# A change to a kernel

A Trainium2 kernel in Tile. Each change is traced through the code before it is run; then its result is given, and at the end why.

## The inputs

From the reference program:

~~~python
D_MODEL = 1024
BATCH = 1
SEQ = 512
DEPTH = 2
ATT_HEADS = 8
ATT_KV_HEADS = 2
HEAD_DIM = 64
IDX_HEADS = 8
IDX_DIM = 64
TOPK_MAX = 256
Q_BLOCK = 128
ROPE_THETA = 10000.0
RWKV_HEADS = 4
RWKV_HEAD = 64
RWKV_DECAY_LORA = 32
RWKV_A_LORA = 32
RWKV_MV_LORA = 32
RWKV_GATE_LORA = 64
RWKV_GN_EPS = 64e-5
GDN_HEADS = 4
GDN_HEAD = 64
GDN_CONV = 4
GDN_CHUNK = 64
D_FF = 2816
NORM_EPS = 1e-6
ATT_W = ATT_HEADS * HEAD_DIM
KV_W = ATT_KV_HEADS * HEAD_DIM
RWKV_W = RWKV_HEADS * RWKV_HEAD
GDN_W = GDN_HEADS * GDN_HEAD
MIX_W = ATT_W + RWKV_W + GDN_W
ATT_SPLITS = (ATT_W, KV_W, KV_W, IDX_HEADS * IDX_DIM, IDX_DIM, IDX_HEADS)
RWKV_SPLITS = (RWKV_W, RWKV_W, RWKV_W, RWKV_DECAY_LORA, RWKV_A_LORA, RWKV_GATE_LORA)
GDN_SPLITS = (GDN_W, GDN_W, GDN_W, GDN_W, GDN_HEADS, GDN_HEADS)
RWKV_IN = sum(RWKV_SPLITS)
GROUP_SPLITS = (sum(ATT_SPLITS), RWKV_IN, sum(GDN_SPLITS))
IN_W = sum(GROUP_SPLITS)
GRID_W = 64
CTX_LEN = 256
N_EVEN = (DEPTH + 1) // 2
N_ODD = DEPTH // 2
def setup_inputs(seed=0):
    out = dict(first_inputs(seed))
    for name, value in second_inputs(seed + 1).items():
        if name != "x":
            out[name + "_2"] = value
    return out
def setup_inputs(seed=0):
    import zlib
    import numpy as np
    out = dict(_drawn_inputs(seed))
    spreads = {}
    factors = {'att_q_norm': 8.0,
     'att_k_norm': 8.0,
     'rwkv_a0': 3.08,
     'rwkv_gn_w': 5.625,
     'rwkv_gn_b': 5.206,
     'rwkv_v0': 8.0,
     'rwkv_v_down': 7.233,
     'rwkv_v_up': 7.099,
     'gdn_o_norm': 4.679,
     'ctx_2': 6.401,
     'ada_b_2': 2.751,
     'norm1_g_2': 2.783,
     'norm2_g_2': 4.311,
     'q_norm_g_2': 8.0,
     'kv_norm_g_2': 8.0,
     'q_gain_2': 8.0,
     'k_gain_2': 8.0}
    for name, (base, spread) in spreads.items():
        noise = np.random.default_rng([zlib.crc32(name.encode()), seed]).standard_normal(out[name].shape)
        drawn = base * np.exp(spread * noise) if base else spread * noise
        out[name] = __import__('jax').numpy.asarray(drawn.astype(out[name].dtype))
    for name, factor in factors.items():
        out[name] = (out[name] * factor).astype(out[name].dtype)
    return out
~~~

## The kernel

This version passes the check below. Parts that the changes do not touch are left out, as marked.

~~~python
from contextlib import ExitStack, contextmanager
import math
import numpy as np
import concourse.bass as bass
import concourse.tile as tile
from concourse import mybir
from concourse._compat import with_exitstack
F32 = mybir.dt.float32
F32R = mybir.dt.float32r
I32 = mybir.dt.int32
BF16 = mybir.dt.bfloat16
AF = mybir.ActivationFunctionType
ALU = mybir.AluOpType
AX = mybir.AxisListType
D = 1024
T = 512
F = 2816
KD = D // 128
NF = F // 128
SL = 1024
EPS = 1e-6
UH = T // 2 + 2
DEC = math.exp(-0.5)
BIG = 1e30
SEL = -3e38
BUFS = {"xs": 16, "x": 8, "w": 4, "c": 17, "a": 17, "g": 12}
BANKS = {"pj": 2, "c": 2, "a": 2, "x": 2}
def _const_table():
# ... lines 29 to 41 left out
    a2 = np.concatenate([np.tile((p2 // 64).astype(f)[:, None] * inv2, 2), np.tile((p2 % 64).astype(f)[:, None] * inv2, 2)], 1).astype(f)
    sg2 = np.tile(np.repeat([-1.0, 1.0], 8), 2).astype(f)
# ... lines 44 to 53 left out
_CT = _const_table()
_CO = {}
# ... lines 56 to 59 left out
_CN = _o
_PF = [("ffn_norm0", 8), ("ffn_norm1", 8), ("mix_norm", 8), ("mu", 7), ("w0", 2), ("a0", 2), ("k_k", 2), ("k_a", 2),
       ("r_k", 2), ("gn_w", 2), ("gn_b", 2), ("v0", 2), ("conv", 24), ("o_norm", 1),
       ("q_norm", 64), ("k_norm", 64), ("a_log", 4), ("dt_bias", 4)]
_PO = {}
# ... lines 65 to 68 left out
_PN = _o
_QF = [("norm1_g0", 8), ("norm1_g1", 8), ("norm2_g0", 8), ("norm2_g1", 8), ("ada_b0", 48), ("ada_b1", 48),
       ("q_norm_g", 3), ("kv_norm_g", 2), ("conv_w", 12), ("q_gain", 96), ("k_gain", 96), ("q0", 1)]
_QO = {}
# ... lines 73 to 76 left out
_QN = _o
def bc(ap, shape):
    return ap.to_broadcast(shape)
class Net:
    def __init__(self, ctx, tc, cst):
        self.ctx, self.tc, self.nc = ctx, tc, tc.nc
        nc = self.nc
        self.xp = ctx.enter_context(tc.tile_pool(name="xp", bufs=1))
        self.sm = ctx.enter_context(tc.tile_pool(name="sm", bufs=2))
        self.fp = ctx.enter_context(tc.tile_pool(name="fp", bufs=1))
        self.wraw = ctx.enter_context(tc.tile_pool(name="wraw", bufs=3))
        self.whi = ctx.enter_context(tc.tile_pool(name="whi", bufs=2))
        self.wlo = ctx.enter_context(tc.tile_pool(name="wlo", bufs=2))
        self.ps = ctx.enter_context(tc.tile_pool(name="ps", bufs=1, space=bass.MemoryType.PSUM))
        self.dr = ctx.enter_context(tc.tile_pool(name="dr", bufs=1, space=bass.MemoryType.DRAM))
        self.cst = self.xp.tile([128, _CN], F32, name="cst")
        self.reset = self.xp.tile([128, T], BF16, name="reset")
# ... lines 94 to 100 left out
    def phase(self):
        self.base += 400000
        self.next = {}
        self.tc.cur_priority = self.base
    @contextmanager
    def stream(self, tag, level):
        old, pri = self.tag, self.tc.cur_priority
        key = (tag, level)
        self.tag, self.tc.cur_priority = tag, self.next.get(key, self.base + int(level * 40000))
        yield
        self.next[key] = self.tc.cur_priority
        self.tag, self.tc.cur_priority = old, pri
    def c(self, name):
        o, n = _CO[name]
        return self.cst[:, o:o + n]
    def f(self, name="f", dt=F32, tag=None):
        tag = tag or self.tag
        return self.fp.tile([128, T], dt, tag=tag, name=name, bufs=BUFS[tag])
    def bank(self, name="bank", tag=None):
        tag = tag or {"w": "pj", "g": "x"}.get(self.tag, self.tag)
        return self.ps.tile([128, 512], F32, tag=tag, name=name, bufs=BANKS[tag])
    def s(self, shape, name, bufs=2):
        return self.sm.tile(shape, F32, tag=f"{self.tag}_{name}", name=name, bufs=bufs)
    def slab(self, src, k, n):
        nc = self.nc
        raw = self.wraw.tile([128, SL], F32, tag="wraw", name="wraw")
        hi = self.whi.tile([128, SL], F32R, tag="whi", name="whi")
        lo = self.wlo.tile([128, SL], F32R, tag="wlo", name="wlo")
        nc.sync.dma_start(out=raw[:, :k * n].rearrange("p (k n) -> p k n", k=k), in_=src)
        nc.scalar.copy(out=hi[:, :k * n], in_=raw[:, :k * n])
        nc.vector.tensor_sub(out=lo[:, :k * n], in0=raw[:, :k * n], in1=hi[:, :k * n].bitcast(F32))
        v = lambda t: t[:, :k * n].rearrange("p (k n) -> p k n", k=k)
        return v(hi), v(lo)
    def mm3(self, out, wh, wl, xh, xl, start, stop):
        mm = self.nc.tensor.matmul
        mm(out, lhsT=wh, rhs=xh, start=start, stop=False)
        mm(out, lhsT=wh, rhs=xl, start=False, stop=False)
        mm(out, lhsT=wl, rhs=xh, start=False, stop=stop)
    def split(self, src, hi, lo):
        self.nc.scalar.copy(out=hi, in_=src)
        self.nc.vector.tensor_sub(out=lo, in0=src, in1=hi.bitcast(F32))
    def rsqrt(self, src, n, eps):
        nc = self.nc
        v, y, t = self.s([128, n], f"rsv{n}"), self.s([128, n], f"rsy{n}"), self.s([128, n], f"rst{n}")
# ... lines 145 to 155 left out
        return y
    def rsqrt3(self, src, n, eps):
        nc = self.nc
        v, y, t = self.s([128, n], f"rsv{n}"), self.s([128, n], f"rsy{n}"), self.s([128, n], f"rst{n}")
        nc.vector.tensor_scalar(out=v, in0=src, scalar1=eps, scalar2=None, op0=ALU.add)
        nc.vector.tensor_scalar(out=y.bitcast(I32), in0=v.bitcast(I32), scalar1=-0.5, scalar2=float(0x5f3759df),
                                op0=ALU.mult, op1=ALU.add)
        for _ in range(3):
            nc.vector.tensor_mul(out=t, in0=y, in1=y)
            nc.vector.scalar_tensor_tensor(out=t, in0=t, scalar=-0.5, in1=v, op0=ALU.mult, op1=ALU.mult)
            nc.vector.scalar_tensor_tensor(out=y, in0=t, scalar=1.5, in1=y, op0=ALU.add, op1=ALU.mult)
        return y
# ... lines 168 to 181 left out
    def rms(self, acc, ones, nt, eps, tag=None, copy=True):
# ... lines 183 to 193 left out
            nc.tensor.matmul(b[:, t * 128:(t + 1) * 128], lhsT=bc(rc[:, t:t + 1], [128, 128]), rhs=self.c("ident"),
                             start=(t == 0), stop=(t == nt - 1))
        if not copy:
            return rc, b
        r = self.xp.tile([128, T], F32, tag="rstd", name="rstd", bufs=1)
        nc.vector.tensor_copy(out=r[:, :nt * 128], in_=b[:, :nt * 128])
        return rc, r
    def sumsq(self, xs, w=T):
        nc = self.nc
        acc = None
        for i, x in enumerate(xs):
            sq = self.f("sq")
            nc.scalar.activation(out=sq[:, :w], in_=x, func=AF.Square)
            if i + 1 == len(xs):
                return [acc, sq]
            if acc is not None:
                nc.vector.tensor_add(out=sq[:, :w], in0=acc[:, :w], in1=sq[:, :w])
            acc = sq
# ... lines 212 to 258 left out
    def down(self, x, hh, hl, w, order, scale, banks=(("a", "a", "x", "x"), ("pj", "pj", "c", "c")), fill=iter(())):
        nc = self.nc
        nk = len(order)
        for half in range(2):
# ... lines 263 to 271 left out
            for d in range(4):
                dd = half * 4 + d
                sc = scale if isinstance(scale, float) else scale[:, dd:dd + 1]
                nc.vector.scalar_tensor_tensor(out=x[dd], in0=pb[d], scalar=sc, in1=x[dd],
                                               op0=ALU.mult, op1=ALU.add)
class Mix:
    def __init__(self, net, l, x, par, w_in, lup, v_down, v_up, w_out, vfirst):
# ... lines 279 to 283 left out
        xd = n.dr.tile([128, KD, T], F32, name=f"xd{l}")
        for k in range(KD):
            nc.sync.dma_start(out=xd[:, k], in_=x[k])
        self.lp = net.xp.tile([128, 256], F32, tag="lp", name="lp")
# ... lines 288 to 293 left out
        def go(part, tag="c", level=0):
            with n.stream(tag, level):
                next(part, None)
# ... lines 297 to 340 left out
    def p(self, name, j=None):
        o, n = _PO[name]
        return self.par[:, o:o + n] if j is None else self.par[:, o + j:o + j + 1]
    def proj_fm(self, c0, n=128):
        with self.n.stream("w", 2):
            wh, wl = self.n.slab(self.w_in[:, c0:c0 + n].rearrange("(k p) n -> p k n", p=128), KD, n)
            b = self.n.bank("pf")
            for k in range(KD):
                self.n.mm3(b[:n], wh[:, k], wl[:, k], self.xh[k], self.xl[k], k == 0, k == KD - 1)
            P = self.n.f("pz")
            self.nc.vector.tensor_mul(out=P[:n], in0=b[:n], in1=self.r[:n])
        return P
    def proj_tm(self, c0, evac, tiles=range(4)):
        with self.n.stream("w", 2):
            bs = [self.n.bank("pt") for _ in range(2)]
            for kh in range(2):
                wh, wl = self.n.slab(self.w_in[kh * 512:(kh + 1) * 512, c0:c0 + 256].rearrange("(k p) n -> p k n", p=128), 4, 256)
                for j, t in enumerate(tiles):
                    o = bs[j // 2][:, (j % 2) * 256:(j % 2 + 1) * 256]
                    for k in range(4):
                        kk = kh * 4 + k
                        ts = slice(t * 128, (t + 1) * 128)
                        mm = self.nc.tensor.matmul
                        s0 = kh == 0 and k == 0 and j % 2 == 0
                        e0 = kh == 1 and k == 3 and (j % 2 == 1 or j == len(tiles) - 1)
                        mm(o, lhsT=self.xh[kk][:, ts], rhs=wh[:, k], start=s0, stop=False)
                        mm(o, lhsT=self.xh[kk][:, ts], rhs=wl[:, k], start=False, stop=False)
                        mm(o, lhsT=self.xl[kk][:, ts], rhs=wh[:, k], start=False, stop=e0)
            for j, t in enumerate(tiles):
                evac(t, bs[j // 2][:, (j % 2) * 256:(j % 2 + 1) * 256])
    def tr(self, out, in_):
        self.nc.tensor.transpose(out, in_, self.n.c("ident")[:in_.shape[0], :in_.shape[0]])
    def misc(self):
        nc, n = self.nc, self.n
        t = self.proj_fm(0, 80)
        b = n.bank("mxt")
        for i in range(4):
            self.tr(b[:, i * 80:(i + 1) * 80], t[:80, i * 128:(i + 1) * 128])
        self.xt = n.xp.tile([128, 4, 80], F32, tag="xt", name="xt")
        nc.scalar.copy(out=self.xt, in_=b[:, :320].rearrange("p (t c) -> p t c", t=4))
    def rope_tables(self, g):
        nc = self.nc
        cd = self.n.c("cosd").rearrange("p (t c) -> p t c", t=4)
        sd = self.n.c("sind").rearrange("p (t c) -> p t c", t=4)
        ab = self.n.f("ropet").rearrange("p (a t c) -> p a t c", a=2, t=4)
        a, b = ab[:, 0], ab[:, 1]
        g3 = g.rearrange("p (o c) -> p o c", o=1)
        nc.gpsimd.tensor_mul(out=a, in0=cd, in1=bc(g3, [128, 4, 64]))
        for h in range(2):
            o, s = slice(h * 32, h * 32 + 32), slice(32 - h * 32, 64 - h * 32)
            nc.gpsimd.tensor_mul(out=b[:, :, o], in0=sd[:, :, o], in1=bc(g3[:, :, s], [128, 4, 32]))
        return a, b
    def rope(self, x, a, b, nh, out):
        nc = self.nc
        x3 = x.rearrange("p (h c) -> p h c", h=nh)
        u3 = self.n.f("rpu", tag="x")[:, :nh * 64].rearrange("p (h c) -> p h c", h=nh)
        w = lambda m: bc(m.rearrange("p (o c) -> p o c", o=1), [128, nh, m.shape[1]])
        for h in range(2):
            o, s = slice(h * 32, h * 32 + 32), slice(32 - h * 32, 64 - h * 32)
            nc.vector.tensor_mul(out=u3[:, :, o], in0=x3[:, :, s], in1=w(b[:, o]))
        nc.gpsimd.tensor_mul(out=out, in0=x3, in1=w(a))
        nc.vector.tensor_add(out=out, in0=out, in1=u3)
    def stack_q(self, x):
# ... lines 404 to 408 left out
        for e in range(2):
            q = self.n.f("qs", F32R)
            src = b[e * 64:(e + 1) * 64]
            nc.scalar.copy(out=q[0:64], in_=src)
            nc.vector.tensor_sub(out=q[64:128], in0=src, in1=q[0:64].bitcast(F32))
            qe.append(q)
        return [qe[h % 2][:, (h // 2) * 128:(h // 2 + 1) * 128] for h in range(8)]
    def proj_q(self, c0, tiles=range(4)):
        qs = {t: self.n.f("qtm") for t in tiles}
        for s in range(2):
            self.proj_tm(c0 + s * 256, lambda t, b: self.nc.scalar.activation(
                out=qs[t][:, s * 256:(s + 1) * 256], in_=b, func=AF.Copy, scale=self.rc[:, t:t + 1]), tiles)
        return qs
    def index_in(self):
# ... lines 423 to 427 left out
        for t in range(4):
            self.rope(self.xt[:, t, 0:64], cd[:, t], sd[:, t], 1, ki2[:, t, 0:1, :])
            nc.gpsimd.tensor_copy(out=ki2[:, t, 1, :], in_=ki2[:, t, 0, :])
        b = n.bank("kiT")
        for t in range(4):
# ... lines 433 to 442 left out
        mk = n.xp.tile([128, 1152], BF16, tag="px", name="msk")
        self.msk = [n.c("cm"), mk[:, 0:256], mk[:, 256:640], mk[:, 640:1152]]
    def index(self, t):
# ... lines 446 to 449 left out
        acc = n.f("acc")
        nc.gpsimd.memset(acc[:, :w - 128], 0.0)
        nc.gpsimd.tensor_copy(out=acc[:, w - 128:w], in_=n.c("cm"))
        for h in range(8):
            b = n.bank("lg")
            nc.tensor.matmul(b[:, :w], lhsT=q[h], rhs=self.kih[:, :w], start=True, stop=False)
            nc.tensor.matmul(b[:, :w], lhsT=q[h], rhs=self.kil[:, :w], start=False, stop=True)
            nc.scalar.activation(out=b[:, :w], in_=b[:, :w], func=AF.Relu, scale=self.wabs[:, t, h:h + 1])
            nc.vector.scalar_tensor_tensor(out=acc[:, :w], in0=b[:, :w], scalar=self.wsgn[:, t, h:h + 1],
# ... lines 459 to 465 left out
    def att_in(self):
# ... lines 467 to 469 left out
        def evac(t, b):
            nc.scalar.activation(out=kk[:, t * 128:(t + 1) * 128], in_=b[:, 0:128], func=AF.Copy, scale=self.rc[:, t:t + 1])
            nc.scalar.activation(out=self.v[:, t], in_=b[:, 128:256], func=AF.Copy, scale=self.rc[:, t:t + 1])
# ... lines 473 to 480 left out
        for t in range(4):
# ... lines 482 to 484 left out
            nc.vector.tensor_mul(out=kr[:, :, 1, :], in0=kr[:, :, 0, :], in1=s)
            nc.gpsimd.tensor_copy(out=kr[:, :, 0, :], in_=kr[:, :, 1, :])
            for g in range(2):
                self.tr(b[g][:, t * 128:(t + 1) * 128], kr[:, g].rearrange("p a c -> p (a c)"))
# ... lines 489 to 503 left out
    def att_out(self):
        n = self.n
        for i in range(4):
            self.yh[i], self.yl[i] = n.f(f"yh{i}", F32R, "xs"), n.f(f"yl{i}", F32R, "xs")
            for t in range(4):
                ts = slice(t * 128, (t + 1) * 128)
                n.split(self.o[t][:, i * 128:(i + 1) * 128], self.yh[i][:, ts], self.yl[i][:, ts])
    def att(self, t, sb, pb):
# ... lines 512 to 518 left out
        for g in range(2):
            p = [n.f("p", tag="x") for _ in range(4)]
            for r in range(4):
                h = g * 4 + r
                b = n.bank("s", sb)
                nc.tensor.matmul(b[:, :w], lhsT=qs[h], rhs=self.kh[g][:, :w], start=True, stop=False)
                nc.tensor.matmul(b[:, :w], lhsT=qs[h], rhs=self.kl[g][:, :w], start=False, stop=True)
                nc.vector.tensor_tensor_reduce(out=p[r][:, :w], in0=b[:, :w], in1=self.msk[t], scale=1.0, scalar=-3e38,
                                               op0=ALU.add, op1=ALU.max, accum_out=mx[:, h:h + 1])
# ... lines 528 to 534 left out
            for s in range(t + 1):
# ... lines 536 to 538 left out
                pT = n.f("pT", tag="x")
                (nc.scalar.copy if s % 2 else nc.vector.tensor_copy)(out=pT, in_=b)
                for e in range(2):
                    nc.tensor.matmul(o[e * 64:(e + 1) * 64, g * 256:(g + 1) * 256],
                                     lhsT=self.v[:, s, g * 64:g * 64 + 64],
                                     rhs=pT.rearrange("p (a e q) -> p a e q", a=2, e=2)[:, :, e, :],
                                     start=(s == 0 and g == 0), stop=(s == t and g == 1))
        self.o.append(n.f("oe"))
        nc.scalar.copy(out=self.o[t], in_=o)
    def half(self, name):
        return [self.n.f(name).rearrange("p (i c) -> p i c", i=4) for _ in range(2)]
    def core(self, G, R, KH, RT, PC, extra=None, beta=None):
        nc, n, sm = self.nc, self.n, self.sm
        n.uid += 1
        s1 = n.dr.tile([64, 2064], F32, name=f"s1_{n.uid}")
        s2 = n.dr.tile([2, 64, 256], F32, name=f"s2_{n.uid}")
# ... lines 555 to 558 left out
        for th in range(2):
# ... lines 560 to 563 left out
        X = x16[:, 0].rearrange("p (r c) -> p r c", r=16)
        nc.gpsimd.memset(x16[:, 0], 0.0)
        nc.gpsimd.memset(x16[:, 0, 0:256:17], 1.0)
        for s in range(15):
            a, m = 15 - s, s + 1
            tt = t16[:, :a * m].rearrange("p (r c) -> p r c", r=a)
            nc.vector.tensor_mul(out=tt, in0=bc(d16[:, s, s + 1:16].rearrange("p (r o) -> p r o", o=1), [64, a, m]),
                                 in1=bc(X[:, s:s + 1, 0:m], [64, a, m]))
            nc.vector.tensor_add(out=X[:, s + 1:, 0:m], in0=X[:, s + 1:, 0:m], in1=tt)
        nc.vector.tensor_copy(out=x16[:, 1].rearrange("p (c r) -> p c r", c=16), in_=X.rearrange("p r c -> p c r"))
        q.dma_start(out=s2.rearrange("a p c -> p a c"), in_=x16)
        xs2 = n.f("xs16")
        m16 = n.c("m16").rearrange("p (o g c) -> p o g c", o=1, g=8)
        xs = [xs2[:, a * 128:(a + 1) * 128].rearrange("p (i c) -> p i c", i=8) for a in range(2)]
        for a in range(2):
            q.dma_start(out=xs[a], in_=s2[a].rearrange("(i g) (r c) -> g r i c", i=8, r=16))
        def expand(xs, t):
            for th in range(2):
                nc.vector.tensor_mul(out=t[th].rearrange("p i (g c) -> p i g c", g=8),
                                     in0=bc(xs[:, th * 4:th * 4 + 4].rearrange("p i (o c) -> p i o c", o=1), [128, 4, 8, 16]),
                                     in1=bc(m16, [128, 4, 8, 16]))
        X0 = self.half("X0")
        expand(xs[0], X0)
        w2 = lambda m, k=2: bc(m.rearrange("p (o c) -> p o c", o=1), [128, k, m.shape[1]])
        for th in range(2):
            for e in range(2):
                L = G[th][e][:, :, 0:128]
                nc.vector.tensor_mul(out=L, in0=L, in1=w2(n.c("off16")))
        def prod(lhs, rhs, fin):
            for th in range(2):
                b = n.bank("lv")
                for i in range(4):
                    nc.tensor.matmul(b[:, i * 128:(i + 1) * 128], lhsT=lhs[th][:, i], rhs=rhs(th, i) if callable(rhs) else rhs[th][:, i],
                                     start=(i == 0), stop=(i == 3))
                fin(th, b.rearrange("p (i c) -> p i c", i=4))
        ST = self.half("ST")
        prod(X0, lambda th, i: G[th][i % 2][:, i // 2, 0:128], lambda h, b: nc.scalar.copy(out=ST[h], in_=b))
        v = R
        for _ in range(3):
            w = self.half("v") if v is R else v
            prod(ST, v, lambda h, b: nc.vector.tensor_add(out=w[h], in0=b, in1=R[h]))
            v = w
        XT0 = self.half("XT0")
        expand(xs[1], XT0)
        WU = self.half("WU")
        if beta is None:
            prod(XT0, v, lambda h, b: nc.scalar.copy(out=WU[h], in_=b))
        else:
            prod(XT0, v, lambda h, b: nc.vector.tensor_mul(
                out=WU[h].rearrange("p (u e) c -> p u e c", e=2), in0=b.rearrange("p (u e) c -> p u e c", e=2),
                in1=bc(beta[:, 2 * h:2 * h + 2], [128, 2, 2, 128])))
        blocks = [(th, u, e) for th in range(2) for u in range(2) for e in range(2)]
        es = lambda e: slice(e * 64, e * 64 + 64)
        tok = lambda th, u: slice(th * 256 + u * 128, th * 256 + u * 128 + 128)
        bR = n.bank("bR")
        for th, u, e in blocks:
            nc.tensor.matmul(bR[es(e), tok(th, u)], lhsT=WU[th][:, 2 * u + e, 0:64], rhs=G[th][e][:, u, 128:256],
                             start=(th + u == 0), stop=(th + u == 2))
        nc.vector.tensor_add(out=RT, in0=bR, in1=RT)
        DG = n.f("DG").rearrange("p (c k) -> p c k", c=8)
        nc.gpsimd.tensor_mul(out=DG, in0=w2(n.c("i64"), 8), in1=bc(PC, [128, 8, 64]))
        M, B = self.half("M"), self.half("B")
        for th in range(2):
            nc.gpsimd.memset(M[th], 0.0)
            nc.gpsimd.memset(B[th], 0.0)
        for cp in range(2):
            cs = slice(cp * 64, cp * 64 + 64)
            b = n.bank("bMB")
            col = lambda a, th, u: slice(a * 256 + (th * 2 + u) * 64, a * 256 + (th * 2 + u) * 64 + 64)
            for th, u, e in blocks:
                nc.tensor.matmul(b[es(e), col(0, th, u)], lhsT=WU[th][cs, 2 * u + e, 0:64], rhs=KH[cs, th * 4 + 2 * u + e],
                                 start=(th + u == 0), stop=False)
            for th, u, e in blocks:
                i = th * 4 + 2 * u + e
                nc.tensor.matmul(b[es(e), col(1, th, u)], lhsT=KH[cs, i], rhs=WU[th][cs, 2 * u + e, 64:128], start=False,
                                 stop=(th + u == 2 and extra is None))
                if extra is not None:
                    nc.tensor.matmul(b[es(e), col(1, th, u)], lhsT=extra[0][cs, i], rhs=extra[1][cs, i], start=False, stop=(th + u == 2))
            for th in range(2):
                for e in range(2):
                    v = lambda a: a[es(e), cp::2, es(e)]
                    src = lambda a: b[es(e), a * 256 + th * 128:a * 256 + (th + 1) * 128].rearrange("p (u k) -> p u k", u=2)
                    nc.vector.tensor_add(out=v(M[th]), in0=src(0), in1=DG[es(e), th * 4 + cp:th * 4 + 4:2])
                    nc.scalar.copy(out=v(B[th]), in_=src(1))
        yield
        bY = n.bank("bY")
        for th, u, e in blocks:
            nc.tensor.matmul(bY[es(e), tok(th, u)], lhsT=WU[th][:, 2 * u + e, 64:128], rhs=G[th][e][:, u, 128:256],
                             start=(th + u == 0), stop=False)
        S = self.half("S")
        st = lambda c: B[0][:, 0] if c == 1 else S[c // 4][:, c % 4]
        for c in range(1, 8):
            nc.tensor.matmul(bY[:, c * 64:c * 64 + 64], lhsT=st(c), rhs=RT[:, c * 64:c * 64 + 64], start=False, stop=(c == 7))
            if c < 7:
                b = n.bank("bS")
                nc.tensor.matmul(b[:, 0:128], lhsT=M[c // 4][:, c % 4], rhs=st(c), start=True, stop=True)
                nc.vector.tensor_add(out=st(c + 1), in0=b[:, 0:128], in1=B[c // 4][:, c % 4])
        return bY
    def compact(self, sq, sel):
        b = self.n.bank("cmp")
        for t in range(4):
            self.nc.tensor.matmul(b[:, 2 * t:2 * t + 2], lhsT=sq[:, t * 128:(t + 1) * 128], rhs=self.n.c(sel), start=(t == 0), stop=(t == 3))
        return b[:, 0:8]
    def spread(self, y):
        b = self.n.bank("spr")
        w = self.n.f("wide")
        self.nc.scalar.copy(out=w.rearrange("p (i c) -> p i c", i=8), in_=bc(y.rearrange("p (i o) -> p i o", o=1), [128, 8, 64]))
        for t in range(4):
            self.nc.tensor.matmul(b[:, t * 128:(t + 1) * 128], lhsT=w[:, t * 128:(t + 1) * 128],
                                  rhs=self.n.c("ident"), start=(t == 0), stop=(t == 3))
        return b
    def to_tm(self, x):
        b = self.n.bank("tm")
        for t in range(4):
            self.tr(b[:, t * 128:(t + 1) * 128], x[:, t * 128:(t + 1) * 128])
        return b.rearrange("p (i c) -> p i c", i=8)
    def shifted(self, c0, j, out):
        nc = self.nc
        P = self.proj_fm(c0)
        nc.scalar.activation(out=out, in_=P, func=AF.Copy, scale=self.omu[:, j:j + 1])
        nc.vector.scalar_tensor_tensor(out=out[:, 1:T], in0=P[:, 0:T - 1], scalar=self.p("mu", j), in1=out[:, 1:T],
                                       op0=ALU.mult, op1=ALU.add)
        return out
    def rwkv_in(self):
        nc, n = self.nc, self.n
        c0 = self.c0r = 1360
        self.omu, self.oka = n.s([128, 7], "omu", 1), n.s([128, 2], "oka", 1)
        nc.vector.tensor_scalar(out=self.omu, in0=self.p("mu"), scalar1=-1.0, scalar2=1.0, op0=ALU.mult, op1=ALU.add)
        nc.vector.tensor_scalar(out=self.oka, in0=self.p("k_a"), scalar1=-1.0, scalar2=1.0, op0=ALU.mult, op1=ALU.add)
        lo = self.lo = n.f("lo", tag="w")
# ... lines 694 to 697 left out
        if not self.l:
            for hp in range(2):
                nc.sync.dma_start(out=self.vfirst[hp], in_=self.vs[hp])
        else:
            lv = n.f("lv")
            v_down, v_up = lv[:, 0:64], lv[:32, 64:320]
            nc.sync.dma_start(out=v_down, in_=self.v_down)
            nc.sync.dma_start(out=v_up, in_=self.v_up)
# ... lines 706 to 710 left out
            for hp in range(2):
                b = n.bank("vu")
                nc.tensor.matmul(b, lhsT=v_up[:, hp * 128:(hp + 1) * 128], rhs=vd[:32], start=True, stop=True)
                s, d, vf = [n.f(nm, tag="ca"[hp]) for nm in ("s", "d", "vf")]
                nc.sync.dma_start(out=vf, in_=self.vfirst[hp])
# ... lines 716 to 719 left out
    def rwkv_kr(self, hp):
        c0 = self.c0r
        k = self.shifted(c0 + 256 + hp * 128, 2 + hp, self.n.f("k"))
        return k, self.shifted(c0 + hp * 128, hp, self.n.f("r"))
    def rwkv(self, hp):
# ... lines 725 to 727 left out
        for j in (slice(0, 32), slice(32, 64)):
            b = n.bank("z")
            nc.tensor.matmul(b, lhsT=self.lp[j, hp * 128:(hp + 1) * 128], rhs=self.lo[j], start=True, stop=True)
            z.append(b)
        sg, a = n.f("sg"), n.f("a")
# ... lines 733 to 749 left out
        b = n.bank("bon")
        nc.tensor.matmul(b, lhsT=ro, rhs=bon, start=True, stop=True)
        nc.vector.tensor_mul(out=bon, in0=b, in1=v)
        e1, e2, e3 = n.f("e1"), n.f("e2"), n.f("e3")
# ... lines 754 to 756 left out
        AR = [n.f("AR").rearrange("p (u a c) -> p u a c", u=2, a=2) for _ in range(2)]
        hv = lambda x, th: x[:, th * 256:(th + 1) * 256].rearrange("p (u c) -> p u c", u=2)
        for th in range(2):
# ... lines 760 to 766 left out
        pc = n.s([128, 8, 1], "pcr")
        nc.gpsimd.tensor_copy(out=pc, in_=c8(e3)[:, :, 63:64])
        bh, kh = n.f("bh"), n.f("kh")
        nc.vector.tensor_mul(out=c8(bh), in0=c8(be), in1=bc(pc, [128, 8, 64]))
        nc.vector.tensor_mul(out=c8(kh), in0=c8(ka), in1=bc(pc, [128, 8, 64]))
        R = self.half("R")
# ... lines 773 to 776 left out
        for th in range(2):
            nc.scalar.copy(out=R[th][:, :, 0:64], in_=b8[:, th * 4:th * 4 + 4])
        BH, KH, V = [n.f(nm).rearrange("p (i c) -> p i c", i=8) for nm in ("BH", "KH", "V")]
        nc.scalar.copy(out=BH, in_=self.to_tm(bh))
        nc.scalar.copy(out=KH, in_=self.to_tm(kh))
        nc.scalar.copy(out=V, in_=self.to_tm(v))
        mask = n.cst[:, _CO["strict"][0]:_CO["strict"][0] + 256]
        m2 = bc(mask.rearrange("p (o c) -> p o c", o=1), [128, 2, 256])
        GB = [[n.f("GB").rearrange("p (u c) -> p u c", u=2) for e in range(2)] for th in range(2)]
        def within(src, dst, th):
            for e in range(2):
                es = slice(e * 64, e * 64 + 64)
                b = n.bank("G")
                for u in range(2):
                    t = th * 2 + u
                    nc.tensor.matmul(b[:, u * 256:(u + 1) * 256], lhsT=src[es, t * 128:(t + 1) * 128],
                                     rhs=AR[th][es, u].rearrange("p a c -> p (a c)"), start=(u == 0), stop=(u == 1))
                nc.vector.tensor_mul(out=dst[e], in0=b.rearrange("p (u c) -> p u c", u=2), in1=m2)
        for th in range(2):
            within(be, GB[th], th)
        YE = n.f("YE")
        for th in range(2):
            GK = [n.f("GK").rearrange("p (u c) -> p u c", u=2) for e in range(2)]
# ... lines 800 to 810 left out
        RT = n.f("RT")
        for th in range(2):
            nc.gpsimd.tensor_copy(out=hv(RT, th), in_=AR[th][:, :, 1, :])
        bY = yield from self.core(GB, R, BH, RT, pc, (KH, V))
        y0, y = n.f("y0"), n.f("y")
        nc.vector.tensor_add(out=y0, in0=bY, in1=YE)
        b = n.bank("cen")
        nc.tensor.matmul(b, lhsT=n.c("cen"), rhs=y0, start=True, stop=True)
        nc.scalar.copy(out=y, in_=b)
        sq = n.f("sq")
# ... lines 821 to 825 left out
        b = n.bank("z")
        nc.tensor.matmul(b, lhsT=self.lp[64:128, hp * 128:(hp + 1) * 128], rhs=self.lo[64:128], start=True, stop=True)
        self.y[4 + hp] = n.f("yo", tag="xs")
        nc.vector.tensor_mul(out=self.y[4 + hp], in0=y, in1=b)
    def conv(self, c0, j, name):
        nc = self.nc
        P = self.proj_fm(c0)
        o, t = self.n.f(name), self.n.f("cv")
        nc.scalar.activation(out=t, in_=P, func=AF.Copy, scale=self.p("conv", 18 + j))
        for i in range(3):
            d = 3 - i
            nc.vector.scalar_tensor_tensor(out=t[:, d:T], in0=P[:, 0:T - d], scalar=self.p("conv", i * 6 + j), in1=t[:, d:T],
                                           op0=ALU.mult, op1=ALU.add)
        nc.scalar.activation(out=o, in_=t, func=AF.Sigmoid)
        nc.vector.tensor_mul(out=o, in0=o, in1=t)
        return o
    def gdn_in(self):
# ... lines 843 to 860 left out
        b = n.bank("gc")
        nc.tensor.matmul(b[:, 0:16], lhsT=n.c("incl"), rhs=gf, start=True, stop=False)
        nc.tensor.matmul(b[:, 16:32], lhsT=n.c("triu"), rhs=gf, start=False, stop=True)
        self.ngc, self.eg = s1("ngc", 4, 4), s1("eg", 2, 4, 4)
        nc.vector.tensor_scalar(out=self.ngc.rearrange("p t h -> p (t h)"), in0=b[:, 0:16], scalar1=-1.0, scalar2=None, op0=ALU.mult)
        nc.scalar.activation(out=self.eg.rearrange("p a t h -> p (a t h)"), in_=b[:, 0:32], func=AF.Exp)
    def gdn(self, hp):
# ... lines 868 to 876 left out
        rr = []
        for src in (k, q):
            sq = n.f("sq")
            nc.scalar.activation(out=sq, in_=src, func=AF.Square)
            y = n.rsqrt3(self.compact(sq, "sel"), 8, 1e-6)
            o = n.s([128, 8], f"rr{len(rr)}")
            nc.vector.tensor_scalar(out=o, in0=y, scalar1=1.0 if not rr else 0.125, scalar2=None, op0=ALU.mult)
            rr.append(o)
        rk, rq = rr
# ... lines 886 to 890 left out
        KQ = [n.f("KQ").rearrange("p (u a c) -> p u a c", u=2, a=2) for _ in range(2)]
        hv = lambda x, th: x[:, th * 256:(th + 1) * 256].rearrange("p (u c) -> p u c", u=2)
        for j, (src, sc) in enumerate(((k, rk), (q, rq))):
            b = self.spread(sc)
            for th in range(2):
                nc.vector.tensor_mul(out=KQ[th][:, :, j, :], in0=hv(src, th), in1=hv(b, th))
        qg = n.f("qg")
        nc.vector.tensor_mul(out=qg, in0=q, in1=self.spread(eq))
        R = self.half("R")
        KH = n.f("KH").rearrange("p (i c) -> p i c", i=8)
# ... lines 901 to 903 left out
        for th in range(2):
            nc.vector.tensor_mul(out=R[th][:, :, 0:64], in0=b[:, th * 4:th * 4 + 4], in1=w8(kgs[:, th * 4:th * 4 + 4]))
        b = self.to_tm(v)
        for th in range(2):
            nc.scalar.copy(out=R[th][:, :, 64:128], in_=b[:, th * 4:th * 4 + 4])
        w3 = lambda m, i: bc(m.rearrange("p (o c) -> p o c", o=1), [128, i, 128])
        DD, GA = [[[n.f(nm).rearrange("p (u c) -> p u c", u=2) for e in range(2)] for th in range(2)] for nm in ("DD", "GA")]
        for th in range(2):
# ... lines 912 to 916 left out
            for e in range(2):
# ... lines 918 to 921 left out
                for u in range(2):
                    t = th * 2 + u
                    nc.scalar.activation(out=dd[:, u, 128:256], in_=dd[:, u, 128:256], func=AF.Exp, bias=self.ngc[:, t, h:h + 1])
                    nc.vector.scalar_tensor_tensor(out=dd[:, u, 0:128], in0=dd[:, u, 128:256], scalar=self.nbeta[:, t, h:h + 1],
                                                   in1=n.c("strict"), op0=ALU.mult, op1=ALU.mult)
                es = slice(e * 64, e * 64 + 64)
                b2 = n.bank("G")
                for u in range(2):
                    nc.tensor.matmul(b2[:, u * 256:(u + 1) * 256], lhsT=KQ[th][es, u, 0], rhs=KQ[th][es, u].rearrange("p a c -> p (a c)"),
                                     start=(u == 0), stop=(u == 1))
                nc.vector.tensor_mul(out=GA[th][e], in0=b2.rearrange("p (u c) -> p u c", u=2), in1=dd)
        w = n.f("wide")
        nc.scalar.copy(out=w.rearrange("p (t e c) -> p t e c", t=4, e=2),
                              in_=bc(g[:, :, hs].rearrange("p t (e o) -> p t e o", o=1), [128, 4, 2, 64]))
# ... lines 936 to 942 left out
        nc.scalar.copy(out=y, in_=bY)
# ... lines 944 to 949 left out
class Block2:
    def __init__(self, net, par):
        self.n, self.tc, self.nc, self.par = net, net.tc, net.nc, par
        self.sm = net.sm
        self.tr = lambda out, in_: self.nc.tensor.transpose(out, in_, net.c("ident")[:in_.shape[0], :in_.shape[0]])
    def p(self, name):
        o, n = _QO[name]
        return self.par[:, o:o + n]
    def ada(self, w, cc):
        nc, n = self.nc, self.n
        self.mod, self.G = [], []
        for l in range(2):
            m = n.xp.tile([128, 2, 48], F32, name=f"mod{l}")
            o = self.p(f"ada_b{l}")
            for c in ((0,) if l else (1, 0)):
                nj = 16 if c else 48
                for a in range(2):
                    act = n.xp.tile([128, D // 2], F32, tag="act", name="act")
                    acc = m[:, c] if a else n.xp.tile([128, 48], F32, tag="acc2", name="acc2")
                    nc.scalar.dma_start(out=act, in_=cc[c, :, a * 512:(a + 1) * 512])
                    nc.scalar.activation(out=act, in_=act, func=AF.Silu)
                    for j in range(0, nj, 2):
                        raw = n.wraw.tile([128, SL], F32, tag="wraw", name="araw")
# ... lines 973 to 983 left out
            G = n.xp.tile([128, 3, 8], F32, name=f"G{l}")
            for i, (c, j, nm) in enumerate(((0, 1, "norm1_g"), (0, 4, "norm2_g"), (1, 1, "norm1_g"))):
                if l == 0 or c == 0:
                    nc.vector.scalar_tensor_tensor(out=G[:, i], in0=m[:, c, j * 8:(j + 1) * 8], scalar=1.0, in1=self.p(f"{nm}{l}"),
                                                   op0=ALU.add, op1=ALU.mult)
            self.G.append(G)
    def mv(self, l, j, c=0):
        return self.mod[l][:, c, j * 8:(j + 1) * 8]
    def proj(self, w, c0, m, hi, lo, width=T, bk="pj"):
        n = self.n
        wh, wl = n.slab(w[:, c0:c0 + m].rearrange("(k p) n -> p k n", p=128), KD, m)
        b = n.bank("pf", bk)
        for k in range(KD):
            n.mm3(b[:m, :width], wh[:, k], wl[:, k], hi[k], lo[k], k == 0, k == KD - 1)
        return b
    def gained(self, xs, g, w):
        nc, n = self.nc, self.n
        hs, ls = [], []
        for j, x in enumerate(xs):
            if j % (T // w) == 0:
                h, l = n.f("gh", F32R), n.f("gl", F32R)
            c = slice((j % (T // w)) * w, (j % (T // w) + 1) * w)
            hs.append(h[:, c])
            ls.append(l[:, c])
            nc.scalar.activation(out=hs[j], in_=x, func=AF.Copy, scale=g[:, j:j + 1])
            nc.vector.scalar_tensor_tensor(out=ls[j], in0=x, scalar=g[:, j:j + 1], in1=hs[j].bitcast(F32), op0=ALU.mult, op1=ALU.subtract)
        return hs, ls
# ... lines 1011 to 1019 left out
        nc.scalar.copy(out=t[:32, :w], in_=b[:32, :w])
# ... lines 1021 to 1023 left out
        nc.scalar.copy(out=pe, in_=b[:, 0:w // 4].rearrange("p (t c) -> p t c", c=32))
# ... lines 1025 to 1029 left out
        nc.scalar.copy(out=gate, in_=self.proj(w_in, 672 + j * 128, 128, hh, hl))
        nc.scalar.copy(out=P, in_=self.proj(w_in, 672 + 512 + j * 128, 128, hh, hl))
# ... lines 1032 to 1039 left out
    def rope32(self, x, t):
        nc, n = self.nc, self.n
        nt, nh = x.shape[1], x.shape[2]
        cos2 = n.c("cos2").rearrange("p (t o c) -> p t o c", t=4, o=1)[:, t:t + nt]
        sin2 = n.c("sin2").rearrange("p (t o c) -> p t o c", t=4, o=1)[:, t:t + nt]
        u = n.f("ru", tag="w")[:, :nt * nh * 32].rearrange("p (t h c) -> p t h c", t=nt, h=nh)
        for a in range(4):
            o, s = slice(a * 8, a * 8 + 8), slice((a ^ 1) * 8, (a ^ 1) * 8 + 8)
            nc.vector.tensor_mul(out=u[:, :, :, o], in0=x[:, :, :, s], in1=bc(sin2[:, :, :, o], [128, nt, nh, 8]))
        nc.vector.tensor_mul(out=x, in0=x, in1=bc(cos2, [128, nt, nh, 32]))
        nc.vector.tensor_add(out=x, in0=x, in1=u)
    def context(self, ctx):
        nc, n = self.nc, self.n
        with n.stream("w", 0.0005):
            ct = [n.f("ctx", tag="xs") for _ in range(4)]
            for k in range(4):
                nc.sync.dma_start(out=ct[k].rearrange("p (k c) -> p k c", k=2), in_=ctx[:, 2 * k:2 * k + 2])
            ct = [ct[k // 2][:, (k % 2) * 256:(k % 2 + 1) * 256] for k in range(KD)]
            r = n.rms(n.sumsq(ct, 256), "od", 2, EPS)[1]
        with n.stream("w", 0.004):
            self.ctx = n.split_mod(ct, self.G[0][:, 2], self.mv(0, 0, 1), 256, r)
        yield
    def mla(self, x, w_in, w_uq, w_ukv, w_o):
        nc, n, sm = self.nc, self.n, self.sm
        G, mv = self.G[0], self.mv
        xd = n.dr.tile([128, KD, T], F32, name="xd2")
        px = n.xp.tile([128, 12, 32], F32, tag="px", name="px")
# ... lines 1067 to 1084 left out
        with n.stream("c", 0.5):
            qg, kg = self.p("q_gain"), self.p("k_gain")
            gg = sm.tile([128, 64], F32, name="gg2", bufs=1)
# ... lines 1088 to 1091 left out
            for hp in range(4):
                wh, wl = n.slab(w_uq[:, hp * 192:(hp + 1) * 192].rearrange("(k p) n -> p k n", p=128), 3, 192)
                for th in range(2):
# ... lines 1095 to 1102 left out
                    Q = q[hp][th]
# ... lines 1104 to 1236 left out
    def fourier(self, x, cd, ct, wf, wq):
# ... lines 1238 to 1240 left out
        A = [[None] * 2 for _ in range(4)]
# ... lines 1242 to 1255 left out
        PQ = [[None] * 4 for _ in range(2)]
        N = [n.f("N", tag="g") for _ in range(2)]
# ... lines 1258 to 1292 left out
        for dq in range(4):
# ... lines 1294 to 1299 left out
            for gp in range(2):
                raw = n.wraw.tile([128, SL], F32, tag="wraw", name="wraw")
                sd = n.wraw.tile([128, SL], F32, tag="wraw", name="wsum")
                hi = n.whi.tile([128, SL], F32R, tag="whi", name="whi")
                lo = n.wlo.tile([128, SL], F32R, tag="wlo", name="wlo")
# ... lines 1305 to 1326 left out
    def ffn(self, x, l, w1, w3, w2, fill=iter(())):
        n = self.n
        n.ffn(x, (*n.split_mod(x, self.G[l][:, 1], self.mv(l, 3)), None), w1, w3, w2, self.mv(l, 5), fill=fill)
@with_exitstack
def kernel_body(ctx: ExitStack, tc: tile.TileContext, a: dict, out: bass.AP):
    nc = tc.nc
    n = Net(ctx, tc, a["cst"])
    par2 = n.xp.tile([128, _QN], F32, name="par2")
    x = [n.f("x", tag="x") for _ in range(KD)]
    pars = [n.sm.tile([128, _PN], F32, name=f"par{l}", bufs=1) for l in range(2)]
# ... lines 1337 to 1347 left out
    vf = [n.dr.tile([128, T], F32, name=f"vf{hp}") for hp in range(2)]
    b2 = Block2(n, par2)
    fill = b2.ada(a["ada_w"], a["cc"])
    for l in range(2):
        par = pars[l]
        P = lambda nm: par[:, _PO[nm][0]:_PO[nm][0] + 8]
# ... lines 1354 to 1371 left out
def _layout(i):
# ... lines 1373 to 1376 left out
    for l in range(2):
        d = {"ffn_norm0": fm(i["ffn_norm"][l, 0]), "ffn_norm1": fm(i["ffn_norm"][l, 1]), "mix_norm": fm(i["mix_norm"][l]),
             "mu": fm(i["rwkv_mu"][l]), "v0": fm(i["rwkv_v0"][0]), "conv": fm(i["gdn_conv"][l]),
             "o_norm": np.tile(np.asarray(i["gdn_o_norm"][l]), 2)[:, None], "q_norm": row(i["att_q_norm"][l]),
# ... lines 1381 to 1384 left out
    A, R = 1352, 1352 + 896
# ... lines 1386 to 1412 left out
def kernel(**inputs):
    import concourse.bacc as _bacc
    from concourse.bass_utils import run_bass_kernel_spmd as _run
    nc = _bacc.Bacc("TRN2", target_bir_lowering=False, num_devices=1)
    arrays = _layout(inputs)
    aps = {k: nc.dram_tensor(f"in_{k}_dram", v.shape, mybir.dt.from_np(v.dtype), kind="ExternalInput").ap() for k, v in arrays.items()}
    out = nc.dram_tensor("out_0_dram", (128, KD, T), F32, kind="ExternalOutput").ap()
    with tile.TileContext(nc) as tc:
        kernel_body(tc, aps, out)
    r = _run(nc, [{f"in_{k}_dram": v for k, v in arrays.items()}], core_ids=[0])
    y = np.asarray(r.results[0]["out_0_dram"])
    return np.ascontiguousarray(y.transpose(2, 1, 0).reshape(1, T, D))
~~~

## The check

Each version is built for the chip and then run in the instruction-level simulator with its race detector on. The run must end, and the outputs must be finite and agree with the reference within bounds. A version can fail by a data race, a semaphore race, a deadlock, NaN or inf, wrong values, a read of memory that it has not written, or a refusal by the build. The simulator fills memory that was never written with NaN and refuses most reads of bytes that still belong to an earlier tile. Tile gives a tile its slot at its first write; tiles of one tag take their slots in the order in which the code first writes them, while other ready work may be reordered; a deadlock over slots is found when the kernel is built. The race detector takes semaphore waits and drains, with what follows from them, as order. Queue order serves between TensorE's matmuls and transposes, except in the row-tile case below; on another engine it does not order a compute instruction's write after an earlier compute instruction's read, whatever the distance. It also counts as data races, when nothing orders them, two engines on one PSUM bank and 32-partition quadrant, reads included; two matmuls from different row tiles of one tiling mode into one bank and quadrant; and two Pool instructions in which different Q7 cores both read or both write the same 16 partitions, the cores being counted from each operand's start partition. A wait on an engine's compute instruction covers its earlier compute instructions. Most reads of SBUF or PSUM bytes last written under another tensor's name are refused, padding included.

## Change 1, to the kernel above

~~~diff
--- before.py
+++ after.py
@@ -598,11 +598,21 @@
                 fin(th, b.rearrange("p (i c) -> p i c", i=4))
         ST = self.half("ST")
         prod(X0, lambda th, i: G[th][i % 2][:, i // 2, 0:128], lambda h, b: nc.scalar.copy(out=ST[h], in_=b))
-        v = R
-        for _ in range(3):
-            w = self.half("v") if v is R else v
-            prod(ST, v, lambda h, b: nc.vector.tensor_add(out=w[h], in0=b, in1=R[h]))
-            v = w
+        u = [self.half("u"), X0]
+        v = u[0]
+        f4 = lambda b: b.rearrange("p (i c) -> p i c", i=4)
+        def times_s(h, rhs):
+            b = n.bank("lv")
+            for j, x in enumerate(rhs):
+                for i in range(4):
+                    nc.tensor.matmul(b[:, i * 128:(i + 1) * 128], lhsT=ST[h][:, i], rhs=x[h][:, i], start=i + j == 0,
+                                     stop=i == 3 and j + 1 == len(rhs))
+            return f4(b)
+        for j in range(2):
+            for h in range(2):
+                nc.scalar.copy(out=u[j][h], in_=times_s(h, [u[0] if j else R]))
+        for h in range(2):
+            nc.vector.tensor_add(out=v[h], in0=times_s(h, [R, u[0], u[1]]), in1=R[h])
         XT0 = self.half("XT0")
         expand(xs[1], XT0)
         WU = self.half("WU")
@@ -622,17 +632,19 @@
         nc.vector.tensor_add(out=RT, in0=bR, in1=RT)
         DG = n.f("DG").rearrange("p (c k) -> p c k", c=8)
         nc.gpsimd.tensor_mul(out=DG, in0=w2(n.c("i64"), 8), in1=bc(PC, [128, 8, 64]))
-        M, B = self.half("M"), self.half("B")
+        MB = [[n.f("MB").rearrange("p (a u c) -> p a u c", a=2, u=2) for _ in range(2)] for _ in range(2)]
         for th in range(2):
-            nc.gpsimd.memset(M[th], 0.0)
-            nc.gpsimd.memset(B[th], 0.0)
+            for cp in range(2):
+                nc.gpsimd.memset(MB[th][cp], 0.0)
         for cp in range(2):
             cs = slice(cp * 64, cp * 64 + 64)
             b = n.bank("bMB")
             col = lambda a, th, u: slice(a * 256 + (th * 2 + u) * 64, a * 256 + (th * 2 + u) * 64 + 64)
+            for e in range(2):
+                nc.tensor.matmul(b[es(e), 0:256], lhsT=n.c("i64")[es(e)], rhs=DG[es(e), cp::2], start=True, stop=False)
             for th, u, e in blocks:
                 nc.tensor.matmul(b[es(e), col(0, th, u)], lhsT=WU[th][cs, 2 * u + e, 0:64], rhs=KH[cs, th * 4 + 2 * u + e],
-                                 start=(th + u == 0), stop=False)
+                                 start=False, stop=False)
             for th, u, e in blocks:
                 i = th * 4 + 2 * u + e
                 nc.tensor.matmul(b[es(e), col(1, th, u)], lhsT=KH[cs, i], rhs=WU[th][cs, 2 * u + e, 64:128], start=False,
@@ -641,23 +653,23 @@
                     nc.tensor.matmul(b[es(e), col(1, th, u)], lhsT=extra[0][cs, i], rhs=extra[1][cs, i], start=False, stop=(th + u == 2))
             for th in range(2):
                 for e in range(2):
-                    v = lambda a: a[es(e), cp::2, es(e)]
-                    src = lambda a: b[es(e), a * 256 + th * 128:a * 256 + (th + 1) * 128].rearrange("p (u k) -> p u k", u=2)
-                    nc.vector.tensor_add(out=v(M[th]), in0=src(0), in1=DG[es(e), th * 4 + cp:th * 4 + 4:2])
-                    nc.scalar.copy(out=v(B[th]), in_=src(1))
+                    nc.scalar.copy(out=MB[th][cp][es(e), :, :, es(e)],
+                                   in_=b[es(e)].rearrange("p (a t u k) -> p t a u k", a=2, t=2, u=2)[:, th])
         yield
         bY = n.bank("bY")
         for th, u, e in blocks:
             nc.tensor.matmul(bY[es(e), tok(th, u)], lhsT=WU[th][:, 2 * u + e, 64:128], rhs=G[th][e][:, u, 128:256],
                              start=(th + u == 0), stop=False)
         S = self.half("S")
-        st = lambda c: B[0][:, 0] if c == 1 else S[c // 4][:, c % 4]
+        mb = lambda a, c: MB[c // 4][c % 2][:, a, c % 4 // 2]
+        st = lambda c: mb(1, 0) if c == 1 else S[c // 4][:, c % 4]
         for c in range(1, 8):
             nc.tensor.matmul(bY[:, c * 64:c * 64 + 64], lhsT=st(c), rhs=RT[:, c * 64:c * 64 + 64], start=False, stop=(c == 7))
             if c < 7:
                 b = n.bank("bS")
-                nc.tensor.matmul(b[:, 0:128], lhsT=M[c // 4][:, c % 4], rhs=st(c), start=True, stop=True)
-                nc.vector.tensor_add(out=st(c + 1), in0=b[:, 0:128], in1=B[c // 4][:, c % 4])
+                nc.tensor.matmul(b[:, 0:128], lhsT=n.c("ident"), rhs=mb(1, c), start=True, stop=False)
+                nc.tensor.matmul(b[:, 0:128], lhsT=mb(0, c), rhs=st(c), start=False, stop=True)
+                nc.scalar.copy(out=st(c + 1), in_=b[:, 0:128])
         return bY
     def compact(self, sq, sel):
         b = self.n.bank("cmp")
~~~

### Trace

1. Hunks, in the diff's order.
 - Hunk 1 replaces three passes `v = S v + R` by `u = [self.half("u"), X0]`. It uses tiles of the stream's tag ("c" or "a", 17 slots each by `BUFS`) and banks "lv" of the same tag (2 slots by `BANKS`). `X0` is written again after its old last use, and the result lands in `u[0]`.
 - Hunk 2 replaces `M`, `B` (4 tiles) by `MB` (4 tiles) and adds two matmuls of `i64` by `DG` per bank "bMB". The `WU` matmuls there lose `start`.
 - Hunk 3 merges the evacuation into one ScalarE copy per (th, e). In the scan, `bS` gets an identity matmul for B, and a ScalarE copy replaces the vector add.

2. Arithmetic of hunk 1. The old code gives v1 = SR+R, v2 = S v1+R, v3 = R+SR+S²R+S³R. The new code has `u[0]` = SR and `u[1]` = S·u0 = S²R, then S(R+u0+u1)+R, the same sum. In `times_s` the start flag is `i + j == 0`, so only the bank's first matmul clears the bits. Later slices find clear bits and overwrite, and slices under j=1,2 add. Each `h` reads only `x[h]`, so writing `v[0]` = `u[0][0]` does not disturb h=1. The values hold.

3. Names. `u` is rebound later by `for th, u, e in blocks`, after its last use as a list. `v` is a list when `prod(XT0, v, ...)` reads it. The old `v = lambda a` is gone with its users. Nothing here breaks.

4. Slots: is there room for `u`? Formerly `X0` was last read by the product that makes `ST`, so its two slots were free when `w = self.half("v")` was first written. Now `X0` is written by `nc.scalar.copy(out=u[j][h], ...)` at j=1 and read by `times_s(h, [R, u[0], u[1]])`. Its tiles therefore stay owned until that last product.
 Live tiles for `rwkv`, each one `[128, T]` slot of the tag:
 - `GB`: 4, read by bR and bY later.
 - `R`: 2, read by the last add.
 - `BH`, `KH`, `V`: 3, read by the bMB matmuls.
 - `RT`: 1, filled before `core`.
 - `YE`: 1, read after `core` by `tensor_add(out=y0, in0=bY, in1=YE)`.
 - `xs2`: 1, read later by `expand(xs[1], XT0)`.
 That is 12. `X0` adds 2 (14) and `ST` adds 2 (16). `u` needs 2 more, 18 in all against 17. `bon`, written before `core` by `tensor_mul(out=bon, in0=b, in1=v)`, would be one more if a left-out line reads it afterwards. It is not needed for the excess.

5. Check against the passing code. With `X0` gone at `half("v")`: 12 + `ST` 2 + `v` 2 = 16, or 17 with `bon`, which fits. At `ST` itself: 12 + 2 + 2 = 16 or 17, which also fits. The constant 17 agrees with that peak.

6. Can reordering free a slot before `u[0][1]` needs the eighteenth? Take the better case of 16 live tiles.
 - `u[0][0]` takes slot 17.
 - `u[0][1]`'s copy finds no slot. Its "lv" bank is already written and stays held.
 - `u[1][0]` depends only on `u[0][0]`. It may use the other bank and write `X0[0]`, then that bank frees.
 - The next bank in code order belongs to `u[1][1]`, whose matmul reads `u[0][1]`, which is unwritten.
 - The bank of the h=0 final sum comes after that in the same tag, so it cannot be first written ahead of it.
 - `X0[0]`, `ST[0]` and `R[0]` are all read by that final sum, and `X0[1]`, `ST[1]`, `R[1]` wait for `u[0][1]` itself.
 - `xs2` is released only after `XT0` is written, and `XT0` comes after `u` in the tag.
 - The `GB`, `BH`, `KH`, `V`, `RT`, `YE` readers all come after `WU`.
 Nothing releases a slot, so the wait closes on itself. With 17 live, `u[0][0]` already waits.

7. Does the count rest on an unseen line? `rwkv` lines 725-727 and 800-810 are partly left out, and so are the calls in `Mix.__init__` that choose tags. A yield there could split the tiles over tags. The printed `tag="ca"[hp]` in `rwkv_in` suits one tag per head pair. The printed allocations from `R` to `RT` all use the default tag.

8. `gdn` is lighter: `GA` 4, `R` 2, `KH` 1 and no `extra`. Its total cannot be formed from the printed lines, and the rwkv case is enough.

9. Hunk 2, the added matmul: `lhsT=n.c("i64")[es(e)], rhs=DG[es(e), cp::2]` into `b[es(e), 0:256]`. `DG[:, cp::2]` gives chunks cp, cp+2, cp+4, cp+6, which is (th, u) order at 64 columns each, so the values match `col(0, th, u)`.
 Row tiles: for e=1 the operands start at partition 64. The next writer of `b[64:128]` at cp=0 is `WU[th][0:64, ...]`, row tile 0, in the same 64×64 mode. At cp=1 the crossing is at e=0. Formerly all writers of one bMB bank used row tile `cs` alone.
 The Trainium skill's PSUM page says different row tiles may not access one bank at once and that software must order them. Between TensorE instructions queue order is all that stands here, and it does not serve across row tiles. `DG` and `WU` waits come from other engines and say nothing of the `i64` matmul's completion. This is a second fault, a race, seen only in a run.

10. `first_mm` there: two starts, one per 64-partition half, clear disjoint quadrants. The column-1 half finds its bits clear. The values hold.

11. Hunk 3. `MB[th][cp][es(e), :, :, es(e)]` is 64 × 2 × 2 × 64, and the source `[:, th]` is likewise p, a, u, k. The memsets cover the off-diagonal halves first. For chunk c, `mb` picks `MB[c // 4][c % 2]` and u = `c % 4 // 2`, so c=6 gives MB[1][0], u=1, which is right. In `bS`, B enters through the identity with start, then M·st accumulates, both at full 128 rows. ScalarE reads PSUM and writes SBUF legally. No fault here.

12. Weighing. The slot shortage in step 4 is met at the build, before any instruction runs, and needs no particular schedule. The row-tile race in step 9 would be met only if the build got through. The forecast is a deadlock over the slots of tag "c" or "a", with the race as second choice.

Verdict before the run: it deadlocks (chance of passing: 4 in 100).

### Result

The version deadlocked.

~~~text
DeadlockException: Deadlock detected!
Tile lp_12116 (needed by I-12117, InstDMACopy from kernel.py::288) is waiting for a slot of tag 'lp' (without tag= or offset=, a tile's tag is its name) of pool 'xp' (bufs=1); all of that tag's slots are held by lp_2686.
Tile act_8322 (needed by I-8323, InstDMACopy from kernel.py::981) is waiting for a slot of tag 'act' (without tag= or offset=, a tile's tag is its name) of pool 'xp' (bufs=1); all of that tag's slots are held by act_2031.
Tile pz_4620 (needed by I-4621, InstTensorTensor from kernel.py::351) is waiting for a slot of tag 'w' of pool 'fp' (bufs=4); all of that tag's slots are held by lo_2955, pz_4497, pz_4538, pz_4579.
Tile u_4169 (needed by I-4176, InstTensorCopy from kernel.py::613) is waiting for a slot of tag 'a' of pool 'fp' (bufs=17); all of that tag's slots are held by BH_4012, GB_4033, GB_4034, GB_4035, GB_4036, KH_4013, RT_4098, R_4003, R_4004, ST_4155, ST_4156, V_4014, X0_4147, X0_4148, YE_4053, bon_3974, xs16_4144.
Tile u_3775 (needed by I-3782, InstTensorCopy from kernel.py::613) is waiting for a slot of tag 'c' of pool 'fp' (bufs=17); all of that tag's slots are held by BH_3618, GB_3639, GB_3640, GB_3641, GB_3642, KH_3619, RT_3704, R_3609, R_3610, ST_3761, ST_3762, V_3620, X0_3753, X0_3754, YE_3659, bon_3580, xs16_3750.
Tile pf_5091 (needed by I-5092, InstMatmult from kernel.py::136) is waiting for a slot of tag 'pj' of pool 'ps' (bufs=2); all of that tag's slots are held by pf_4595, pf_5050.
Tile whi_5168 (needed by I-5171, InstTensorCopy from kernel.py::130) is waiting for a slot of tag 'whi' (without tag= or offset=, a tile's tag is its name) of pool 'whi' (bufs=2); all of that tag's slots are held by whi_5086, whi_5127.
Tile wraw_6868 (needed by I-6871, InstDMACopy from kernel.py::129) is waiting for a slot of tag 'wraw' (without tag= or offset=, a tile's tag is its name) of pool 'wraw' (bufs=3); all of that tag's slots are held by wraw_5167, wraw_6808, wraw_6838.
[cut]
~~~

## Trying a fix

Step 4 found it: `u_4169` and `u_3775` want an eighteenth slot of tags 'a' and 'c' (17 each); the listed holders include `X0`, `ST` and `bon`. The repair needs one temporary pair, `X0`. Step 9's row-tile race in "bMB" is mended too. The message is cut.

~~~diff
--- before.py
+++ after.py
@@ -599,6 +599,5 @@
         ST = self.half("ST")
         prod(X0, lambda th, i: G[th][i % 2][:, i // 2, 0:128], lambda h, b: nc.scalar.copy(out=ST[h], in_=b))
-        u = [self.half("u"), X0]
-        v = u[0]
+        v = X0
         f4 = lambda b: b.rearrange("p (i c) -> p i c", i=4)
         def times_s(h, rhs):
@@ -611,7 +610,7 @@
         for j in range(2):
             for h in range(2):
-                nc.scalar.copy(out=u[j][h], in_=times_s(h, [u[0] if j else R]))
+                nc.scalar.copy(out=v[h], in_=times_s(h, [R, v] if j else [R]))
         for h in range(2):
-            nc.vector.tensor_add(out=v[h], in0=times_s(h, [R, u[0], u[1]]), in1=R[h])
+            nc.vector.tensor_add(out=v[h], in0=times_s(h, [R, v]), in1=R[h])
         XT0 = self.half("XT0")
         expand(xs[1], XT0)
@@ -641,6 +640,5 @@
             b = n.bank("bMB")
             col = lambda a, th, u: slice(a * 256 + (th * 2 + u) * 64, a * 256 + (th * 2 + u) * 64 + 64)
-            for e in range(2):
-                nc.tensor.matmul(b[es(e), 0:256], lhsT=n.c("i64")[es(e)], rhs=DG[es(e), cp::2], start=True, stop=False)
+            nc.tensor.matmul(b[:, 0:256], lhsT=n.c("ident"), rhs=DG[:, cp::2], start=True, stop=False)
             for th, u, e in blocks:
                 nc.tensor.matmul(b[es(e), col(0, th, u)], lhsT=WU[th][cs, 2 * u + e, 0:64], rhs=KH[cs, th * 4 + 2 * u + e],
~~~

`X0` holds SR, then S(R+SR), then the old sum; no slot beyond the 17 is asked for, and each `h` reads only its own half. One 128-row `ident` matmul starts each bMB bank, so within the 64-row mode only row tile `cs` writes it. The risk is the check's treatment of the 128-row matmul followed by 64-row ones, and of one start closed by two half-bank stops; by the stated rule only one mode's row tiles race. Chance of passing: 82 in 100.

The patched version passed the check.

The run confirms that the patched version builds and passes; it was not run on a chip. The patch cures the deadlock and adds no order beyond the data's own. It gives up the separate powers in `u` but keeps the sums in PSUM and the reuse of `X0`. The `ident` hunk rode along: no run tested it alone, nor showed the `i64` race that it removes, so its need is not proven by a run.

## Why change 1 failed

The rule that decides the case is in part in the check's text, that a tile takes its slot at its first write, in code order within a tag; the rest is that a slot passes on only when its holder's last use is done. Before the change, the product that makes `ST` was the last reader of `X0`, so the pair from `self.half("v")` took over those two slots and the count just met `BUFS`.

The row tiles have a rule of their own: queue order does not serve between two matmuls from different row tiles of one mode into one bank and quadrant. Before the change, each bMB bank was written from the row tile of `cs` alone.

On a chip. The build stops while the instructions are being ordered, so no program exists and nothing reaches a chip.

The trace in hindsight. The forecast was right. Steps 4 to 6 decided it, by keeping `X0` alive while `u` is wanted. The message settles the doubt over `bon`, left open because lines of `rwkv` are left out: it is held, so the closing remark of step 6, that `u[0][0]` already waits, is the case met. It also settles step 7, where tags might have been split in unseen lines: the 17 holders share one tag. Step 8's `no extra` for `gdn` rests on a left-out call. Step 9's row-tile race was never run, since the build stopped first; the patched version lacks it.

To carry over. When a change to this kernel reuses a dead tile as scratch beside newly allocated tiles of the same tag, recount every tile live at that point against the tag's slots, since the reuse extends the old tile's life.
